# A change to a kernel

A Trainium2 kernel in raw Bass. Each change is traced through the code before it is run; then its result is given, and at the end why.

## The inputs

From the reference program:

~~~python
D_MODEL = 1024
BATCH = 1
SEQ = 512
DEPTH = 1
DEC_BATCH = 8
DEC_SEQ = 8
PAST_LEN = 1024
PAGE_SIZE = 128
POOL_WIDTH = D_MODEL // 2
POOL_WINDOWS = (2, 4, 8, 16)
POOL_GROUPS = len(POOL_WINDOWS)
POOL_GROUP_WIDTH = POOL_WIDTH // POOL_GROUPS
POOL_STATE = max(POOL_WINDOWS) - 1
HEAD_DIM = 64
N_HEADS = (D_MODEL - POOL_WIDTH) // HEAD_DIM
N_KV = 2
REP = N_HEADS // N_KV
NSA_WIDTH = N_HEADS * HEAD_DIM
KV_WIDTH = N_KV * HEAD_DIM
L_CMP = 32
STRIDE = 16
L_SEL = 64
TOP_N = 16
WINDOW = 512
N_BUCKETS = 32
MAX_DIST = 128
D_FF = ((8 * D_MODEL // 3 + 127) // 128) * 128
IN_WIDTH = POOL_WIDTH + NSA_WIDTH + 6 * KV_WIDTH + 3 * N_HEADS
ALPHA = (2.0 * DEPTH) ** 0.25
BETA = (8.0 * DEPTH) ** -0.25
Q_BLOCK = 64
LN_EPS = 1e-5
NEG = -1e30
kernel_name = "hymba_pool_nsa_macaron_decode_step"
~~~

The reference program's inputs, by name, type and shape:

~~~text
x_prompt: float32 [1, 512, 1024]
x_sample: float32 [8, 8, 1024]
c_prompt: float32 [1, 1024]
c_sample: float32 [8, 1024]
cache_k_cmp: float32 [1, 80, 128, 2, 64]
cache_v_cmp: float32 [1, 80, 128, 2, 64]
cache_k_slc: float32 [1, 80, 128, 2, 64]
cache_v_slc: float32 [1, 80, 128, 2, 64]
page_table: int32 [8, 8]
state_k_win: float32 [1, 8, 512, 2, 64]
state_v_win: float32 [1, 8, 512, 2, 64]
state_pool: float32 [1, 8, 15, 512]
w_ada: float32 [1, 1024, 9216]
b_ada: float32 [1, 9216]
ln_gain: float32 [1, 3, 1024]
ln_bias: float32 [1, 3, 1024]
w_ffn1_in: float32 [1, 1024, 5632]
w_ffn1_out: float32 [1, 2816, 1024]
w_ffn2_in: float32 [1, 1024, 5632]
w_ffn2_out: float32 [1, 2816, 1024]
w_in: float32 [1, 1024, 1816]
w_phi_k1: float32 [1, 2048, 64]
w_phi_k2: float32 [1, 64, 64]
w_phi_v1: float32 [1, 2048, 64]
w_phi_v2: float32 [1, 64, 64]
cmp_pos: float32 [1, 32, 64]
w_pool: float32 [1, 4, 128, 128]
pool_scale: float32 [1, 512]
w_out: float32 [1, 1024, 1024]
rel_bias: float32 [8, 32]
~~~

## The kernel

This version passes the check below. Parts that the changes do not touch are left out, as marked.

~~~python
from contextlib import ExitStack
import numpy as np
import concourse.bass as bass
from concourse import mybir
F32 = mybir.dt.float32
F32R = mybir.dt.float32r
I32 = mybir.dt.int32
ALU = mybir.AluOpType
ACT = mybir.ActivationFunctionType
AX = mybir.AxisListType
P = 128
D = 1024
KT = D // P
TP = 512
NB = 8
NI = 8
TS = NB * NI
T = TP + TS
HT = T // 2
NC = 1 + NB
TT, NT = 96, T // 96
FF = 2816
FT = FF // P
# ... lines 24 to 27 left out
LC, STR = 32, 16
CP = (TP - LC) // STR + 1
# ... lines 30 to 34 left out
ALPHA = 2.0 ** 0.25
# ... lines 36 to 41 left out
BTW = EOFF + PAST + NI
BWW = EOFF + WIN + NI
WCH = KT * P
# ... lines 45 to 51 stand in the diff
    CH0[_n], SL0[_n] = _c, tuple(_s)
    _c, _s = _c + _k, [_s[0] + _a, _s[1] + _b]
NCHUNK = _c
PV_BADA, PV_G, PV_B, PV_PS = 0, 72, 96, 120
PV_N = 124
SHIFT = (0, 24, 48)
SCALE = (8, 32, 56)
GATE = (16, 40, 64)
ACOL = 256
ADA_PRE, ADA_IN, ADA_OUT = 8, FT, 36 - 8 - FT
# ... lines 62 to 67 left out
def build(nc, x_prompt, x_sample, c_prompt, c_sample, cache_k_cmp, cache_v_cmp, cache_k_slc, cache_v_slc,
# ... lines 69 to 73 left out
    ds = bass.ds
    with ExitStack() as ctx:
        def sb(name, shape, dt=F32, where=ctx):
            return where.enter_context(nc.sbuf_tensor(name, shape, dt))
        def sem(name):
            return ctx.enter_context(nc.semaphore(name))
        XT = sb("XT", [P, KT, T])
        RAW = sb("RAW", [P, 2, WCH])
        over_w = ExitStack()
        WH = sb("WH", [P, 2, WCH], F32R, over_w)
        WL = sb("WL", [P, 2, WCH], F32R, over_w)
        over_w.close()
        AR3 = sb("AR3", [P, 4 * WCH])
        AW = sb("AW", [P, 2, WCH])
        ADA = sb("ADA", [P, 72, NC])
        PV = sb("PV", [P, PV_N])
        CT = sb("CT", [P, KT, 32])
        SEL = sb("SEL", [P, NC])
        IDN = sb("IDN", [P, P])
        ONE = sb("ONE", [P, P])
        EPSC = sb("EPSC", [P, 1])
        IX = sb("IX", [1, NB * NPG], I32)
        T2 = sb("T2", [P, 2, T])
# ... lines 97 to 100 left out
        MU = sb("MU", [P, T])
# ... lines 102 to 104 left out
        over = ExitStack()
        UH = sb("UH", [P, KT, T], F32R, over)
        UL = sb("UL", [P, KT, T], F32R, over)
# ... lines 108 to 113 stand in the diff
        def carve(ar, size, sizes):
            at, out = 0, {}
            for name, n in sizes:
                out[name] = ar[:, at:at + n]
                at += n
            assert at <= size, (at, size)
            return out
        v0 = carve(AR1, AR1N, [("XN", 5 * D), ("CN", D), ("CSL", D), ("PVN", P), ("TAB", NBKT), ("BT", BTW), ("BW", BWW),
                               ("AP", (ADA_PRE - 1) * KT * ACOL)])
        AP = v0["AP"].rearrange("p (s n) -> p s n", n=KT * ACOL)
# ... lines 124 to 127 left out
        ps = ctx.enter_context(nc.psum_tensor("ps", [P, 8, 512], F32))
        BTD = nc.dram_tensor("bt_dram", [NH, BTW], F32, kind="Internal").ap()
        BWD = nc.dram_tensor("bw_dram", [NH, BWW], F32, kind="Internal").ap()
        raw_full = [sem("raw_full0"), sem("raw_full1")]
        hi_done = sem("hi_done")
        split_done = sem("split_done")
        chunk_mm = sem("chunk_mm")
        slot_free = [sem("slot_free0"), sem("slot_free1")]
# ... lines 136 to 140 left out
        hh_done = sem("hh_done")
        hl_done = sem("hl_done")
# ... lines 143 to 164 left out
        ln_out = sem("ln_out")
        u32_ready = sem("u32_ready")
        us_ready = sem("us_ready")
# ... lines 168 to 187 stand in the diff
            return ap.rearrange("p (h t) -> p h t", h=2)
        def tile_at(tensor, m):
            return tensor[:, ds(m, 1), :].rearrange("p a (h t) -> p (a h) t", h=2)
        def load_chunk(sp, n, slot, parts):
            sp.wait_ge(split_done, n + 1)
            for dst, src in parts:
                sp.dma_start(dst, src).then_inc(raw_full[slot], 16)
        DMAS = {"ffn1_in": 1, "ffn1_out": 1, "w_in": 2, "w_out": 3, "ffn2_in": 1, "ffn2_out": 1}
        RF0 = {}
# ... lines 197 to 204 left out
        def hi(act, n, slot, full):
            act.wait_ge(raw_full[slot], full)
            act.wait_ge(chunk_mm, n + 1)
            nc.scalar.activation(WH[:, slot, :], RAW[:, slot, :], ACT.Copy).then_inc(hi_done, 1)
        def lo(dve, n, slot):
            dve.wait_ge(hi_done, n + 1)
            nc.vector.tensor_tensor(WL[:, slot, :], RAW[:, slot, :], WH[:, slot, :].bitcast(F32),
                                    ALU.subtract).then_inc(split_done, 1)
# ... lines 213 to 234 left out
        def product(pe, n, wslot, uslot, k0, nk, RH, RL, first, last, made=None, hook=None):
# ... lines 236 to 255 left out
        def split_args(ph, j, it=None, per=0):
            n = CH0[ph] + j
            slot = n % 2
            k = (j - (slot - CH0[ph]) % 2) // 2
            full = landed(ph, slot, k)
            if it is not None:
                n = n + it * per
                full = full + it * (16 * DMAS[ph] * (per // 2))
            return n, slot, full
        AFTER = ("ffn1_in", "w_in", "ffn2_in")
        UCNT = (0, 1, 3)
        def mod_dve(m, i):
# ... lines 268 to 278 left out
            nc.vector.tensor_tensor(us, us, sh, ALU.add).then_inc(u32_ready, 1)
        def mod_lo(dve, m, i):
            dve.wait_ge(uh_done, KT * UCNT[i] + m + 1)
            nc.vector.tensor_tensor(UL[:, m, :], T2[:, m % 2, :], UH[:, m, :].bitcast(F32),
                                    ALU.subtract).then_inc(u_split, 1)
        def mod_hi(act, m, i):
            act.wait_ge(u32_ready, KT * i + m + 1)
# ... lines 286 to 292 stand in the diff
            for j in range(NT):
                mm = nc.tensor.matmul(ps[0:TT, bank, col + j:col + j + 1], src[:, j * TT:(j + 1) * TT], ONE[:, 0:1],
# ... lines 295 to 301 left out
        def pivot_sums(pe, i):
            pe.wait_ge(stat_in, PIVOT_SUM(i))
            token_sums(RS, 4, 0).then_inc(stat_mm, 1)
        def pivot_spread(pe, i):
            pe.wait_ge(stat_in, PIVOT(i))
            token_spread(PIV, 6).then_inc(stat_mm, 1)
        def part_sums(pe, i):
            pe.wait_ge(stat_in, Z_SUM(i))
            token_sums(RS, 4, 0)
        def ln_pe(pe, i):
            pe.wait_ge(sq_summed, i + 1)
            token_sums(SQS[i][:, 0, :], 4, NT).then_inc(stat_mm, 1)
            pe.wait_ge(stat_in, Z_LAST(i))
            token_sums(XT[:, KT - 1, :], 5, 0).then_inc(stat_mm, 1)
            pe.wait_ge(slot_free[0], SL0[f"ln{i}"][0] + 1)
            pe.wait_ge(sq_ready, KT * (i + 1))
            token_sums(SQS[i][:, KT - 1, :], 0, 0).then_inc(stat_mm, 1)
            pe.wait_ge(stat_in, MEAN(i))
            token_spread(MUS, 6).then_inc(stat_mm, 1)
            pe.wait_ge(stat_in, RSTD(i))
            token_spread(RSV, 4).then_inc(stat_mm, 1)
# ... lines 323 to 329 left out
        def squares(act, i, m0, m1):
            for m in range(m0, m1):
                act.wait_ge(dev_ready, KT * i + m + 1)
                nc.scalar.activation(SQS[i][:, m, :], SQS[i][:, m, :], ACT.Square).then_inc(sq_ready, 1)
        def residual_last(dve, i, gate, count):
# ... lines 335 to 347 left out
        def ln_dve(dve, i, mod):
# ... lines 349 to 362 left out
            nc.vector.scalar_tensor_tensor(out=VAR, in0=ps[0:TT, 0, 0:NT], scalar=1.0 / D, in1=REST,
                                           op0=ALU.mult, op1=ALU.add).then_inc(var_ready, 1)
            nc.vector.drain()
            dve.sem_inc(slot_free[0], 1)
            dve.wait_ge(sd_ready, i + 1)
            nc.vector.reciprocal(RSV, SDV).then_inc(stat_in, 1)
            def center(m):
                nc.vector.tensor_tensor(tok2(XT[:, m, :]), tok2(XT[:, m, :]), BMU, ALU.subtract)
# ... lines 371 to 378 stand in the diff
                if m < KT:
                    if m >= 2:
                        nc.vector.drain()
# ... lines 382 to 405 stand in the diff
                                     scale=ADA[:, SCALE[mod] + m, 0:1]).then_inc(xn_read, 1)
                act.wait_ge(us_ready, KT * (mod - 1) + m + 1)
                act.wait_ge(xn_read, KT * (mod - 1) + m + 1)
                nc.scalar.activation(UH[:, m, :], T2[:, m % 2, :], ACT.Copy).then_inc(uh_done, 1)
        def ln_pool(pool, i, mod):
# ... lines 411 to 416 left out
            def modulated(m):
                pool.wait_ge(normed, KT * i + m + 1)
                if m >= 2:
                    pool.wait_ge(u_split, KT * UCNT[mod] + m - 1)
                xs = XT[:, m, TP:T].rearrange("p (b t) -> p b t", b=NB)
                us = T2[:, m % 2, TP:T].rearrange("p (b t) -> p b t", b=NB)
                sc = ADA[:, SCALE[mod] + m, 1:NC].unsqueeze(2).to_broadcast([P, NB, NI])
                sh = ADA[:, SHIFT[mod] + m, 1:NC].unsqueeze(2).to_broadcast([P, NB, NI])
# ... lines 425 to 437 stand in the diff
            buf = T2[:, 0, :]
            nc.vector.tensor_tensor(buf[:, 0:HT].unsqueeze(1), ps[:, 2 * s:2 * s + 1, 0:HT],
# ... lines 440 to 442 left out
            nc.vector.tensor_tensor(buf[:, TP:T].rearrange("p (b t) -> p b t", b=NB),
                                    ps[:, 2 * s + 1, TP - HT:HT].rearrange("p (b t) -> p b t", b=NB),
                                    g[:, 0, 1:NC].unsqueeze(2).to_broadcast([P, NB, NI]),
                                    ALU.mult).then_inc(slot_free[s], 1)
# ... lines 447 to 451 left out
        def ffn_pe(pe, i):
            a, b = f"ffn{i}_in", f"ffn{i}_out"
            def in_body(it, first):
                for j in range(4):
                    s = j % 2
                    if not first or j > 1:
                        pe.wait_ge(slot_free[s], SL0[a][s] + 1 + it * 2 + j // 2)
# ... lines 459 to 464 stand in the diff
                            ada_part(pe, n, j // 2, 0)
                            ada_part(pe, n, j // 2, 1)
                            ada_add(pe, n - 1, 1 - j // 2, 4, it * (4 * NC) + (j // 2) * 2 * NC)
            in_body(0, True)
            with pe.Fori(1, FT // 2) as it:
# ... lines 470 to 475 stand in the diff
                    pe.wait_ge(slot_free[s], SL0[b][s] + 1 + it)
                    k0 = 0
                    n = it * 2 + (s + ADA_PRE + ADA_IN)
                    for c, nk in enumerate(OUTK):
                        j = 3 * s + c
                        product(pe, CH0[b] + it * 6 + j, (CH0[b] + j) % 2, s, k0, nk, HH, HL, c == 0, c == 2)
                        k0 += nk
                        if ada and c == 1:
                            ada_part(pe, n, s, 0)
                            ada_part(pe, n, s, 1)
                    if ada:
# ... lines 487 to 493 stand in the diff
                k0 = 0
                for c, nk in enumerate(OUTK):
                    j = 3 * s + c
# ... lines 497 to 512 stand in the diff
            for j in range(4):
# ... lines 514 to 533 stand in the diff
            if i == 1 and j == 2:
                ada_copy(act, it * 2 + ADA_PRE, 0, 1)
            f = it * 2 + j // 2
            if j % 2 == 0:
                act.wait_ge(chunk_mm, CH0[a] + it * 4 + (j + 3))
# ... lines 539 to 545 stand in the diff
            if nxt:
                lo(dve, *nxt)
            f = it * 2 + j // 2
            if j % 2 == 1:
                dve.wait_ge(slot_free[0], SL0[a][0] + 2 + it * 2 + j // 2)
                dve.wait_ge(chunk_mm, CH0[a] + it * 4 + (j + 3))
# ... lines 552 to 559 stand in the diff
                in_dve(dve, i, a, 0, j, split_args(a, j + 1)[:2] if j else None)
            with dve.Fori(1, FT // 2 - 1) as it:
                for j in range(4):
                    n, s, _f = split_args(a, j + 1, it, 4)
                    in_dve(dve, i, a, it, j, (n, s))
# ... lines 565 to 607 stand in the diff
            col = (it * 2 + j // 2) * P + (j % 2) * FF
            load_chunk(sp, CH0[a] + it * 4 + j, slot,
                       [(RAW[:, slot, :].rearrange("p (k n) -> p k n", k=KT),
# ... lines 611 to 617 stand in the diff
                        ffn_in_load(sp, 1, 0, j, w1)
# ... lines 619 to 621 left out
            with sp.Fori(1 if i == 1 else 0, FT // 2) as it:
                for j in range(4):
                    ffn_in_load(sp, i, it, j, w1)
# ... lines 625 to 630 stand in the diff
                    c = j % 3
                    k0, nk = sum(OUTK[:c]), OUTK[c]
                    load_chunk(sp, CH0[b] + it * 6 + j, slot,
                               [(RAW[:, slot, 0:nk * P].rearrange("p (k n) -> p k n", k=nk),
                                 w2v[:, k0:k0 + nk, ds((it * 2 + j // 3) * P, P)])])
# ... lines 636 to 646 stand in the diff
            sp.dma_start(AW[:, half, :].rearrange("p (k n) -> p k n", k=4),
                         wav[:, 4 * half:4 * half + 4, ds(n * ACOL, ACOL)]).then_inc(ada_full[half], 16)
        def ada_part(pe, n, odd, half, pre=None):
            if half == 0:
                pe.wait_ge(ada_s, n + 1)
            if pre is None:
                pe.wait_ge(ada_full[half], (n - ADA_PRE) * 16 + 16)
                src = AW[:, half, :]
            else:
                pe.wait_ge(apre_full[n], 16)
                src = pre[:, half * 4 * ACOL:(half + 1) * 4 * ACOL]
# ... lines 658 to 662 left out
        def ada_add(pe, n, odd, bank, col, src=T2[:, 1, 0:2 * ACOL]):
# ... lines 664 to 668 left out
        def ada_copy(act, n, odd, late, dst=T2[:, 1, 0:2 * ACOL]):
# ... lines 670 to 687 left out
        def ada_evac_in(dve):
            dve.wait_ge(ada_sum, 2 + ADA_PRE + 1 + ADA_IN)
            ada_evac(2 * ADA_PRE, 4, 2 * NC, 2 * ADA_IN)
            nc.vector.tensor_scalar(ADA[:, SCALE[1]:SCALE[1] + 8, :], ADA[:, SCALE[1]:SCALE[1] + 8, :], 1.0, None, ALU.add)
            nc.vector.tensor_scalar(ADA[:, GATE[0]:GATE[0] + 8, :], ADA[:, GATE[0]:GATE[0] + 8, :], 0.5, None, ALU.mult)
            nc.vector.drain()
            ada_fold(1)
        def ada_evac_out(dve):
            dve.wait_ge(ada_sum, 2 + ADA_PRE + 1 + ADA_IN + ADA_OUT)
            ada_evac(2 * (ADA_PRE + ADA_IN), 5, 0, 2 * ADA_OUT)
            nc.vector.tensor_scalar(ADA[:, SCALE[2]:SCALE[2] + 8, :], ADA[:, SCALE[2]:SCALE[2] + 8, :], 1.0, None, ALU.add)
            nc.vector.tensor_scalar(ADA[:, GATE[2]:GATE[2] + 8, :], ADA[:, GATE[2]:GATE[2] + 8, :], 0.5, None, ALU.mult)
            nc.vector.drain()
            ada_fold(2)
# ... lines 702 to 707 left out
        QT = v1["QT"].rearrange("p (m t) -> p m t", m=15)
        NAT = v1["NAT"].rearrange("p (t n) -> p t n", t=5)
        NATP = v1["PX"][:, 0:1024].rearrange("p (t n) -> p t n", t=2)
        MKC, MVC, MKS, MVS, MKW, MVW, MG = 8, 9, 10, 11, 12, 13, 14
# ... lines 712 to 1487 left out
        NMX, SUM, WGT = MU[:, 0:8], MU[:, 16:24], MU[:, 32:40]
# ... lines 1489 to 1491 left out
        BV = MU[:, 144:146]
# ... lines 1493 to 1530 left out
        SSUM, WS = RS[:, 512:514], RS[:, 514:516]
        NMA, NMB, NMS, NMW = (RS[:, 516 + k:517 + k] for k in range(4))
# ... lines 1533 to 1557 left out
        FILLS = [("K", 0, k) for k in range(6)] + [("K", 1, k) for k in range(6)]
# ... lines 1559 to 1579 left out
        def ring_evac(eng, f, dst, n, cols, scale=None):
# ... lines 1581 to 1762 left out
        def compress_evac(eng, kv, q):
            for b in range(NB):
# ... lines 1765 to 1767 left out
                for g in range(NG):
                    dst = KT8[64 * q:64 * q + 64, g, b]
                    src = ps[64 * g:64 * g + 64, 2 * (b % 2) + q, :].rearrange("p (j l) -> p l j", l=8)
# ... lines 1771 to 1775 left out
        def compress_gelu(act, kv):
# ... lines 1777 to 1783 left out
            nc.scalar.activation(HG[:, NB * CS:NB * CS + CP], ps[:, 6 + kv, 0:CP], ACT.Gelu_apprx_tanh,
                                 bias=BV[:, kv:kv + 1]).then_inc(hg_ready, 1)
        block = ctx.enter_context(nc.Block())
        @block.sync
        def _(sp):
# ... lines 1789 to 1805 left out
                        ffn_in_load(sp, 1, 0, j, w_ffn1_in)
# ... lines 1807 to 1819 stand in the diff
            nc.gpsimd.memset(IDN[:, :], 0.0)
# ... lines 1821 to 1864 left out
            pool.dma_start(BWD, BW[0:NH, :]).then_inc(bt_out, 16)
# ... lines 1866 to 1872 stand in the diff
            act.sem_inc(ada_s, 2)
            act.wait_ge(c_in, 32)
            nc.scalar.activation(CSL[0:NC, :], CN[0:NC, :], ACT.Silu).then_inc(c_silu, 1)
            act.wait_ge(c_t, 1)
            act.wait_ge(consts, 1)
            nc.scalar.activation(CT[:, :, 0:NC], ps[:, 6, 0:KT * NC].rearrange("p (k c) -> p k c", c=NC),
                                 ACT.Copy).then_inc(ct_ready, 1)
# ... lines 1880 to 1904 left out
            ln_act(act, 0, 1)
# ... lines 1906 to 1914 stand in the diff
            pe.sem_inc(ada_mm, 2)
# ... lines 1916 to 1954 left out
            ln_pe(pe, 0)
# ... lines 1956 to 1987 stand in the diff
            dve.sem_inc(hl_done, 1)
            dve.sem_inc(kt_d, 2)
            dve.sem_inc(slot_free[0], 1)
            dve.sem_inc(slot_free[1], 1)
# ... lines 1992 to 2019 left out
            ln_dve(dve, 0, 1)
# ... lines 2021 to 2029 stand in the diff
        'cmp_pos', 'w_pool', 'pool_scale', 'w_out', 'rel_bias']
_KVP, _KVS, _KVW = (1, 1, TP, NG, DH), (1, NB, NI, NG, DH), (1, NB, WIN, NG, DH)
# ... lines 2032 to 2044 left out
    for i, (shape, dtype) in enumerate(_OUTS):
# ... lines 2046 to 2050 left out
~~~

## The check

Each version is built for the chip and then run in the instruction-level simulator with its race detector on. The run must end, and the outputs must be finite and agree with the reference within bounds. A version can fail by a data race, a semaphore race, a deadlock, NaN or inf, wrong values, a read of memory that it has not written, or a refusal by the build. The simulator fills memory that was never written with NaN and refuses most reads of bytes that still belong to an earlier tile. The race detector takes semaphore waits and drains, with what follows from them, as order. Queue order serves between TensorE's matmuls and transposes, except in the row-tile case below; on another engine it does not order a compute instruction's write after an earlier compute instruction's read, whatever the distance. It also counts as data races, when nothing orders them, two engines on one PSUM bank and 32-partition quadrant, reads included; two matmuls from different row tiles of one tiling mode into one bank and quadrant; and two Pool instructions in which different Q7 cores both read or both write the same 16 partitions, the cores being counted from each operand's start partition. A wait on an engine's compute instruction covers its earlier compute instructions. Most reads of SBUF or PSUM bytes last written under another tensor's name are refused, padding included.

## Change 1, to the kernel above

~~~diff
--- before.py
+++ after.py
@@ -45,7 +45,7 @@
 OUTK = (8, 7, 7)
 PHASES = [("setup", 0, 4, 4), ("ffn1_in", 2 * FT, FT, FT), ("ffn1_out", 3 * KT, 4, 4), ("ln0", 0, 1, 0),
           ("w_in", 15, 8, 7), ("w_out", 8, 4, 4), ("ln1", 0, 1, 0), ("ffn2_in", 2 * FT, FT, FT),
-          ("ffn2_out", 3 * KT, 4, 4), ("ln2", 0, 1, 0), ("y", 0, 3, 2)]
+          ("ffn2_out", 2 * FT, 0, 0)]
 CH0, SL0 = {}, {}
 _c, _s = 0, [0, 0]
 for _n, _k, _a, _b in PHASES:
@@ -108,6 +108,10 @@
         HH = sb("HH", [P, FT, T], F32R, over)
         HL = sb("HL", [P, FT, T], F32R, over)
         over.close()
+        over2 = ExitStack()
+        sb("under_h", [P, 2 * KT * T], F32, over2)
+        H2 = sb("H2", [P, FT, 2 * T], F32R, over2)
+        over2.close()
         AR2N, AR1N = 2 * KT * T, 2 * FT * T
         AR2 = sb("AR2", [P, AR2N])
         AR1 = sb("AR1", [P, AR1N])
@@ -168,20 +172,8 @@
         xn_read = sem("xn_read")
         uh_done = sem("uh_done")
         u_split = sem("u_split")
-        y_t = [sem("y_t0"), sem("y_t1")]
-        y_a, y_d = sem("y_a"), sem("y_d")
+        y_done, y_pool = sem("y_done"), sem("y_pool")
         y_out = sem("y_out")
-        YN = AR1[:, 0:5 * D].rearrange("p (t n) -> p t n", t=5)
-        def y_bank(t, half):
-            return ((0, 1, 2, 3, 2), (0, 1, 6, 7, 3))[half][t]
-        def y_evac(eng, t, half):
-            n = P if t < 4 else TS
-            eng.wait_ge(y_t[half], t + 1)
-            dst, src = YN[0:n, t, half * 512:half * 512 + 512], ps[0:n, y_bank(t, half), :]
-            if eng is nc.scalar:
-                nc.scalar.activation(dst, src, ACT.Copy).then_inc(y_a, 1)
-            else:
-                nc.vector.tensor_copy(dst, src).then_inc(y_d, 1)
         def psv(s):
             return ps[:, 2 * s:2 * s + 2, 0:HT]
         def tok2(ap):
@@ -286,7 +278,7 @@
             nc.scalar.activation(UH[:, m, :], T2[:, m % 2, :], ACT.Copy).then_inc(uh_done, 1)
         SQA = AR2[:, 0:KT * T].rearrange("p (m t) -> p m t", m=KT)
         SQB = AR1[:, AR1N - KT * T:AR1N].rearrange("p (m t) -> p m t", m=KT)
-        SQS = (SQA, SQB, SQA)
+        SQS = (SQA, SQB)
         PIV, ZA, QA, MUS, DEV, REST, VAR, SDV, RSV = (STT[:, q * NT:(q + 1) * NT] for q in range(9))
         BMU, BRS = ps[:, 6:8, 0:HT], ps[:, 4:6, 0:HT]
         def token_sums(src, bank, col):
@@ -371,8 +363,7 @@
             dve.wait_ge(stat_mm, MEAN_BC(i))
             center(0)
             center(1)
-            if mod is not None:
-                lo(dve, *split_args(AFTER[mod], 1)[:2])
+            lo(dve, *split_args(AFTER[mod], 1)[:2])
             dve.wait_ge(stat_mm, RSTD_BC(i))
             nc.vector.drain()
             for m in range(KT + 1):
@@ -382,24 +373,15 @@
                     nc.vector.tensor_tensor(tok2(XT[:, m, :]), tok2(XT[:, m, :]), BRS, ALU.mult).then_inc(normed, 1)
                     if m + 2 < KT:
                         center(m + 2)
-                if mod is not None and m >= 1:
+                if m >= 1:
                     mod_lo(dve, m - 1, mod)
         def ln_act(act, i, mod):
             squares(act, i, KT - 1, KT)
             act.wait_ge(var_ready, i + 1)
             nc.scalar.activation(SDV, VAR, ACT.Sqrt, bias=EPSC[0:TT, :]).then_inc(sd_ready, 1)
-            if mod is not None:
-                hi(act, *split_args(AFTER[mod], 1))
+            hi(act, *split_args(AFTER[mod], 1))
             for m in range(KT):
                 act.wait_ge(normed, KT * i + m + 1)
-                if mod is None:
-                    nc.scalar.activation(XT[:, m, :], XT[:, m, :], ACT.Identity,
-                                         bias=PV[:, PV_B + 8 * i + m:PV_B + 8 * i + m + 1],
-                                         scale=PV[:, PV_G + 8 * i + m:PV_G + 8 * i + m + 1]).then_inc(ln_out, 1)
-                    if m == KT // 2:
-                        y_evac(act, 0, 0)
-                        y_evac(act, 1, 0)
-                    continue
                 if m >= 2:
                     act.wait_ge(u_split, KT * UCNT[mod] + m - 1)
                 nc.scalar.activation(T2[:, m % 2, 0:TP], XT[:, m, 0:TP], ACT.Identity, bias=ADA[:, SHIFT[mod] + m, 0:1],
@@ -425,13 +407,12 @@
                 nc.gpsimd.tensor_tensor(us, xs, sc, ALU.mult)
                 pool.drain()
                 nc.gpsimd.tensor_tensor(us, us, sh, ALU.add).then_inc(us_ready, 1)
-            if mod is not None:
-                for m in range(KT):
-                    modulated(m)
-                for m in range(KT):
-                    pool.wait_ge(xn_read, KT * (mod - 1) + m + 1)
-                    nc.gpsimd.tensor_scalar(XT[:, m, :], XT[:, m, :], PV[:, PV_G + 8 * i + m:PV_G + 8 * i + m + 1],
-                                            PV[:, PV_B + 8 * i + m:PV_B + 8 * i + m + 1], ALU.mult, ALU.add).then_inc(ln_out, 1)
+            for m in range(KT):
+                modulated(m)
+            for m in range(KT):
+                pool.wait_ge(xn_read, KT * (mod - 1) + m + 1)
+                nc.gpsimd.tensor_scalar(XT[:, m, :], XT[:, m, :], PV[:, PV_G + 8 * i + m:PV_G + 8 * i + m + 1],
+                                        PV[:, PV_B + 8 * i + m:PV_B + 8 * i + m + 1], ALU.mult, ALU.add).then_inc(ln_out, 1)
         def residual(dve, m, s, gate, count):
             dve.wait_ge(chunk_mm, count)
             g = ADA[:, ds(m + GATE[gate], 1), :]
@@ -459,6 +440,8 @@
                         product(pe, CH0[a] + it * 4 + j, (CH0[a] + j) % 2, s, 0, KT, UH, UL, True, True)
                     elif j == 0 and i == 2:
                         first_pair(pe, a, KT * 3)
+                    if i == 2 and first and j == 1:
+                        gate_rows_pe(pe)
                     if i == 1:
                         n = it * 2 + (j // 2 + ADA_PRE)
                         if j % 2 == 1:
@@ -470,6 +453,9 @@
                 in_body(it, False)
             if i == 1:
                 ada_add(pe, ADA_PRE + ADA_IN - 1, 1, 4, 2 * ADA_IN * NC)
+            else:
+                tokens_pe(pe)
+                return
             pe.wait_ge(hl_done, FT * i + 1)
             def out_body(it, ada):
                 for s in range(2):
@@ -487,7 +473,7 @@
                         ada_add(pe, n, s, 5, it * (4 * NC) + s * 2 * NC)
             assert ADA_OUT // 2 == KT // 2 - 1
             with pe.Fori(0, KT // 2 - 1) as it:
-                out_body(it, i == 1)
+                out_body(it, True)
             it = KT // 2 - 1
             for s in range(2):
                 pe.wait_ge(slot_free[s], SL0[b][s] + 1 + it)
@@ -497,16 +483,18 @@
                     product(pe, CH0[b] + it * 6 + j, (CH0[b] + j) % 2, s, k0, nk, HH, HL, c == 0, c == 2)
                     k0 += nk
                     if j == 0:
-                        pivot_sums(pe, 2 * i - 2)
+                        pivot_sums(pe, 0)
                     elif j == 1:
-                        pivot_spread(pe, 2 * i - 2)
+                        pivot_spread(pe, 0)
                     elif j == 4:
-                        part_sums(pe, 2 * i - 2)
+                        part_sums(pe, 0)
         def ffn_act(act, i):
             a, b = f"ffn{i}_in", f"ffn{i}_out"
             hi(act, *split_args(a, 2))
             for j in range(4):
                 in_act(act, i, a, 0, j, split_args(a, j + 1) if j > 1 else None)
+                if i == 2 and j == 1:
+                    gate_rows_act(act)
             with act.Fori(1, FT // 2 - 1) as it:
                 for j in range(4):
                     in_act(act, i, a, it, j, split_args(a, j + 1, it, 4))
@@ -514,20 +502,23 @@
                 q = 4 * (FT // 2 - 1) + j
                 ph, k = next_chunk(a, q)
                 in_act(act, i, a, FT // 2 - 1, j, split_args(ph, k))
+            if i == 2:
+                tokens_act(act)
+                return
             assert ADA_OUT // 2 == KT // 2 - 1
             with act.Fori(0, KT // 2 - 1) as it:
                 for j in range(6):
                     hi(act, *split_args(b, j + 1, it, 6))
-                    if i == 1 and j % 3 == 1:
+                    if j % 3 == 1:
                         ada_copy(act, it * 2 + (j // 3 + ADA_PRE + ADA_IN), j // 3, 1)
             for j in range(6):
                 nxt = next_chunk(b, 6 * (KT // 2 - 1) + j)
                 if nxt:
                     hi(act, *split_args(*nxt))
                 if j == 2:
-                    squares(act, 2 * i - 2, 0, 4)
+                    squares(act, 0, 0, 4)
                 elif j == 3:
-                    squares(act, 2 * i - 2, 4, KT - 1)
+                    squares(act, 0, 4, KT - 1)
         def in_act(act, i, a, it, j, nxt):
             if nxt:
                 hi(act, *nxt)
@@ -539,7 +530,8 @@
                 nc.scalar.activation(tok2(MU[:, :]), psv(0), ACT.Silu).then_inc(slot_free[0], 1)
             else:
                 act.wait_ge(slot_free[1], SL0[a][1] + 2 + it * 2 + j // 2)
-                nc.scalar.activation(HH[:, ds(f, 1), :], T2[:, 0, :].unsqueeze(1), ACT.Copy).then_inc(hh_done, 1)
+                dst = HH[:, ds(f, 1), :] if i == 1 else H2[:, ds(f, 1), 0:T]
+                nc.scalar.activation(dst, T2[:, 0, :].unsqueeze(1), ACT.Copy).then_inc(hh_done, 1)
             if i == 1 and j == 3:
                 ada_copy(act, it * 2 + (ADA_PRE + 1), 1, 1)
         def in_dve(dve, i, a, it, j, nxt):
@@ -552,8 +544,14 @@
                 dve.wait_ge(hl_done, FT * (i - 1) + 1 + f)
                 nc.vector.tensor_tensor(tok2(T2[:, 0, :]), tok2(MU[:, :]), psv(1), ALU.mult).then_inc(slot_free[1], 1)
                 dve.wait_ge(hh_done, FT * (i - 1) + 1 + f)
-                nc.vector.tensor_tensor(HL[:, ds(f, 1), :], T2[:, 0, :].unsqueeze(1),
-                                        HH[:, ds(f, 1), :].bitcast(F32), ALU.subtract).then_inc(hl_done, 1)
+                if i == 1:
+                    nc.vector.tensor_tensor(HL[:, ds(f, 1), :], T2[:, 0, :].unsqueeze(1),
+                                            HH[:, ds(f, 1), :].bitcast(F32), ALU.subtract).then_inc(hl_done, 1)
+                else:
+                    nc.vector.tensor_tensor(H2[:, ds(f, 1), T:T + TS], T2[:, 0, TP:T].unsqueeze(1),
+                                            H2[:, ds(f, 1), TP:T].bitcast(F32), ALU.subtract)
+                    nc.vector.tensor_tensor(H2[:, ds(f, 1), T + TS:2 * T], T2[:, 0, 0:TP].unsqueeze(1),
+                                            H2[:, ds(f, 1), 0:TP].bitcast(F32), ALU.subtract).then_inc(hl_done, 1)
         def ffn_dve(dve, i):
             a, b = f"ffn{i}_in", f"ffn{i}_out"
             for j in range(4):
@@ -565,43 +563,42 @@
             for j in range(4):
                 n, s, _f = split_args(*next_chunk(a, 4 * (FT // 2 - 1) + j))
                 in_dve(dve, i, a, FT // 2 - 1, j, (n, s))
-            if i == 1:
-                ada_evac_in(dve)
+            if i == 2:
+                tokens_dve(dve)
+                return
+            ada_evac_in(dve)
             nc.vector.memset(RS[:, :], 0.0)
             nc.vector.drain()
-            if i == 2:
-                dve.wait_ge(ln_out, 2 * KT)
             def out_body(it, nxts):
                 for s in range(2):
                     for c in range(3):
                         nx = nxts(3 * s + c)
                         if nx:
                             lo(dve, nx[0], nx[1])
-                    residual(dve, it * 2 + s, s, 0 if i == 1 else 2, CH0[b] + it * 6 + (3 * s + 2 + 3))
+                    residual(dve, it * 2 + s, s, 0, CH0[b] + it * 6 + (3 * s + 2 + 3))
                 nc.vector.drain()
             with dve.Fori(0, KT // 2 - 1) as it:
                 out_body(it, lambda j: split_args(b, j + 1, it, 6))
             nc.vector.drain()
             dve.sem_inc(stat_in, 1)
-            it, q = KT // 2 - 1, 2 * i - 2
+            it, q = KT // 2 - 1, 0
             for j in range(6):
                 nxt = next_chunk(b, 6 * it + j)
                 if nxt:
                     lo(dve, *split_args(*nxt)[:2])
                 if j == 0:
-                    if i == 1:
-                        ada_evac_out(dve)
+                    ada_evac_out(dve)
                     pivot_dve(dve, q, KT - 2)
                 elif j == 2:
                     deviations(dve, q, 0, 4)
-                    residual(dve, KT - 2, 0, 0 if i == 1 else 2, CH0[b] + it * 6 + (2 + 3))
+                    residual(dve, KT - 2, 0, 0, CH0[b] + it * 6 + (2 + 3))
                     nc.vector.drain()
                     dve.sem_inc(stat_in, 1)
                 elif j == 3:
                     deviations(dve, q, 4, KT - 1)
                     nc.vector.tensor_scalar(XT[:, KT - 1, :], XT[:, KT - 1, :], ALPHA, None, ALU.mult)
                     nc.vector.drain()
-            residual_last(dve, q, 0 if i == 1 else 2, CH0[b] + it * 6 + (5 + 3))
+            residual_last(dve, q, 0, CH0[b] + it * 6 + (5 + 3))
         def ffn_in_load(sp, i, it, j, w1):
             a = f"ffn{i}_in"
             slot = (CH0[a] + j) % 2
@@ -611,7 +608,6 @@
                          w1[0].rearrange("(k p) n -> p k n", p=P)[:, :, ds(col, P)])])
         def ffn_sp(sp, i, w1, w2):
             a, b = f"ffn{i}_in", f"ffn{i}_out"
-            w2v = w2[0].rearrange("(k p) n -> p k n", p=P)
             if i == 1:
                 for j in range(4):
                     if j >= 2:
@@ -625,6 +621,10 @@
                     if i == 1 and j % 2 == 1:
                         ada_load(sp, it * 2 + (j // 2 + ADA_PRE), 0)
                         ada_load(sp, it * 2 + (j // 2 + ADA_PRE), 1)
+            if i == 2:
+                tokens_sp(sp, w2)
+                return
+            w2v = w2[0].rearrange("(k p) n -> p k n", p=P)
             def out_body(it, ada):
                 for j in range(6):
                     slot = (CH0[b] + j) % 2
@@ -636,11 +636,307 @@
                     if ada and j % 3 == 1:
                         ada_load(sp, it * 2 + (j // 3 + ADA_PRE + ADA_IN), 0)
                         ada_load(sp, it * 2 + (j // 3 + ADA_PRE + ADA_IN), 1)
-            if i == 1:
-                with sp.Fori(0, ADA_OUT // 2) as it:
-                    out_body(it, True)
-            with sp.Fori(ADA_OUT // 2 if i == 1 else 0, KT // 2) as it:
+            with sp.Fori(0, ADA_OUT // 2) as it:
+                out_body(it, True)
+            with sp.Fori(ADA_OUT // 2, KT // 2) as it:
                 out_body(it, False)
+        UNITS = (0, 4, 1, 2, 3)
+        EARLY, LATE = UNITS[:3], UNITS[3:]
+        OBANK = {0: (4, 5), 1: (6, 7), 4: (4, 4), 2: (2, 3), 3: (0, 1)}
+        XA = AR2[:, 0:KT * T]
+        BC = carve(AR2[:, KT * T:AR2N], KT * T, [("gate", D), ("gain", D), ("bias", D), ("gate_s", 512), ("gain_s", 512),
+                                                 ("bias_s", 512)])
+        GROWS = nc.dram_tensor("gate_rows_dram", [NC, D], F32, kind="Internal").ap()
+        NMT, SUMT, SQT, SDT, RST = (MU[:, 8 * q:8 * q + 5] for q in range(5))
+        NMR = MU[:, 40:41]
+        TMP = T2[:, :, :].rearrange("p a n -> p (a n)")
+        def early_columns(f):
+            return AR1[:, 2 * T * f:2 * T * (f + 4)].rearrange("p (k n) -> p k n", k=4)[:, :, 0:256]
+        JUNK = early_columns(0)
+        HSUM = AW[:, 0, :].rearrange("p (h n) -> p h n", h=2)
+        PAIR = MU[:, 64:128]
+        aw_full = sem("aw_full")
+        gt_t, gt_rows, gt_out, bc_in = sem("gt_t"), sem("gt_rows"), sem("gt_out"), sem("bc_in")
+        hs_read, hs_mm, pair_made = sem("hs_read"), sem("hs_mm"), sem("pair_made")
+        xa_t, xa_ready = sem("xa_t"), sem("xa_ready")
+        tok_mm, tok_read = sem("tok_mm"), sem("tok_read")
+        sum_s, sq_s, pair_mm = sem("sum_s"), sem("sq_s"), sem("pair_mm")
+        nm_ready, sdt_ready = sem("nm_ready"), sem("sdt_ready")
+        nmr_ready, xn_done = sem("nmr_ready"), sem("xn_done")
+        def unit(ap, t):
+            return ap[:, t * D:t * D + (D if t < 4 else 512)]
+        def xa2(t):
+            return unit(XA, t).rearrange("p (h n) -> p h n", n=512)
+        def spread_row(name, t):
+            return BC[name if t < 4 else name + "_s"]
+        def obanks(t):
+            return ps[:, OBANK[t][0]:OBANK[t][1] + 1, :]
+        def gate_rows_pe(pe):
+            for m in range(KT):
+                mm = nc.tensor.transpose(ps[0:NC, 4 + m // 4, (m % 4) * P:(m % 4 + 1) * P], ADA[:, GATE[2] + m, :], IDN[:, :])
+            mm.then_inc(gt_t, 1)
+        def gate_rows_act(act):
+            act.wait_ge(gt_t, 1)
+            nc.scalar.activation(AW[0:NC, 0, :].rearrange("p (h n) -> p h n", h=2), ps[0:NC, 4:6, :], ACT.Copy).then_inc(gt_rows, 1)
+        def tokens_pool(pool):
+            pool.wait_ge(gt_rows, 1)
+            pool.dma_start(GROWS, AW[0:NC, 0, :]).then_inc(gt_out, 16)
+            pool.wait_ge(gt_out, 16)
+            pool.wait_ge(chunk_mm, CH0["ffn2_out"] + 2)
+            pool.dma_start(BC["gate"].unsqueeze(1), bass.AP(GROWS.tensor, 0, [[0, P], [D, 1], [1, D]])).then_inc(bc_in, 16)
+            for name, src in (("gain", ln_gain), ("bias", ln_bias)):
+                at = 2 * D
+                pool.dma_start(BC[name].unsqueeze(1), bass.AP(src.tensor, at, [[0, P], [D, 1], [1, D]])).then_inc(bc_in, 16)
+                for h in range(2):
+                    pool.dma_start(BC[name + "_s"][64 * h:64 * h + 64].unsqueeze(1),
+                                   bass.AP(src.tensor, at + 512 * h, [[0, 64], [D, 1], [1, 512]])).then_inc(bc_in, 16)
+            for h in range(2):
+                for b in range(NB):
+                    pool.dma_start(BC["gate_s"][64 * h + NI * b:64 * h + NI * b + NI].unsqueeze(1),
+                                   bass.AP(GROWS.tensor, (1 + b) * D + 512 * h, [[0, NI], [D, 1], [1, 512]])).then_inc(bc_in, 16)
+        BC_LOADS = 1 + 2 * 3 + 2 * NB
+        def raw_at(j):
+            slot, turn = (CH0["ffn2_out"] + j % 3) % 2, 16 * (j // 3 + 1)
+            if j % 3 < 2:
+                return RAW[:, slot, :], raw_full[slot], RF0["ffn2_out"][slot] + turn
+            return AW[:, 1, :], aw_full, turn
+        def tokens_sp(sp, w2):
+            n0 = CH0["ffn2_out"]
+            for j in range(2 * FT):
+                dst, full, _count = raw_at(j)
+                sp.wait_ge(split_done, n0 + j + 1 if j < 2 else n0 + j)
+                k = j % FT
+                sp.dma_start(dst, w2[0, k * P:(k + 1) * P, :]).then_inc(full, 16)
+        def tokens_hi(act, j):
+            n = CH0["ffn2_out"] + j
+            src, full, count = raw_at(j)
+            act.wait_ge(full, count)
+            if j - 2 == FT - 1:
+                act.wait_ge(tok_mm, len(EARLY))
+            else:
+                act.wait_ge(chunk_mm, n + 1 if j - 2 < FT - 1 else n)
+            nc.scalar.activation(WH[:, n % 2, :], src, ACT.Copy).then_inc(hi_done, 1)
+        def tokens_lo(dve, j):
+            n = CH0["ffn2_out"] + j
+            dve.wait_ge(hi_done, n + 1)
+            nc.vector.tensor_tensor(WL[:, n % 2, :], raw_at(j)[0], WH[:, n % 2, :].bitcast(F32), ALU.subtract).then_inc(split_done, 1)
+        def tokens_pe(pe):
+            n0, b = CH0["ffn2_out"], "ffn2_out"
+            def part(j, t, q):
+                k, w = j % FT, (n0 + j) % 2
+                W = (WH, WH, WL)[q]
+                if t == 4 and q == 1:
+                    return None
+                if q == 2:
+                    pe.wait_ge(split_done, n0 + j + 3)
+                at = TP if t == 4 else t * P + (T + TS if q == 1 else 0)
+                src = H2[:, k, at:at + P]
+                for h in range(2):
+                    out = ps[:, OBANK[t][h] if t < 4 else h, :]
+                    mm = nc.tensor.matmul(out, src, W[:, w, h * 512:(h + 1) * 512], start=(k == 0 and q == 0),
+                                          stop=(k == FT - 1 and q == 2))
+                return mm
+            def turn_x(f):
+                t, h = XUNIT[f]
+                if f >= 2:
+                    pe.wait_ge(xa_ready, f - 1)
+                if t < 4:
+                    for q in range(4):
+                        mm = nc.tensor.transpose(ps[:, 2 + f % 2, q * P:(q + 1) * P], XT[:, 4 * h + q, t * P:(t + 1) * P], IDN[:, :])
+                else:
+                    for h in range(2):
+                        for q in range(4):
+                            mm = nc.tensor.matmul(ps[64 * h:64 * h + 64, 2 + f % 2, q * P:(q + 1) * P], XT[:, 4 * h + q, TP:T],
+                                                  IDN[:, :], start=True, stop=True)
+                mm.then_inc(xa_t, 1)
+            def pair_sums(src, col):
+                for h in range(2):
+                    mm = nc.tensor.matmul(ps[64 * h:64 * h + 64, 5, col:col + 1], PAIR, src, start=True, stop=True)
+                mm.then_inc(pair_mm, 1)
+            pe.wait_ge(slot_free[0], SL0[b][0] + 1)
+            for j in range(2 * FT):
+                k, units = j % FT, (EARLY, LATE)[j // FT]
+                pe.wait_ge(hi_done, n0 + j + 1)
+                if j < FT:
+                    pe.wait_ge(hl_done, FT + 2 + k)
+                if j == FT:
+                    pe.wait_ge(xa_ready, len(XFILLS))
+                if j < 2 * FT - 2 and k < FT - 1:
+                    for q in range(3):
+                        for t in units:
+                            if j == FT and q == 0 and t == 3:
+                                pe.wait_ge(hs_read, 1)
+                            mm = part(j, t, q)
+                    mm.then_inc(chunk_mm, 1)
+                elif k == FT - 1 and j < FT:
+                    for t in units:
+                        for q in range(3):
+                            mm = part(j, t, q)
+                        mm.then_inc(tok_mm, 1)
+                elif k == FT - 1:
+                    for t in units:
+                        for c in (j - 1, j):
+                            for q in range(3):
+                                mm = part(c, t, q)
+                        mm.then_inc(tok_mm, 1)
+                if j in XFILLS:
+                    if j == XFILLS[0]:
+                        pe.wait_ge(ln_out, 2 * KT)
+                        pe.wait_ge(slot_free[1], SL0[b][1] + 1)
+                    turn_x(XFILLS.index(j))
+                elif j == FT + 2:
+                    pe.wait_ge(tok_read, 1)
+                    pe.wait_ge(pair_made, 1)
+                    for h in range(2):
+                        mm = nc.tensor.matmul(ps[64 * h:64 * h + 64, 4, :], PAIR, HSUM[:, h, :], start=True, stop=True)
+                    mm.then_inc(hs_mm, 1)
+                elif j == FT + 7:
+                    pe.wait_ge(sum_s, 1)
+                    pair_sums(SUMT[:, 4:5], 0)
+                elif j == FT + 11:
+                    pe.wait_ge(sq_s, 1)
+                    pair_sums(SQT[:, 4:5], 1)
+        XFILLS = [2 + 2 * f for f in range(9)]
+        XUNIT = [(t, h) for t in UNITS for h in range(2 if t < 4 else 1)]
+        def tokens_act(act):
+            for j in range(1, 2 * FT):
+                if j == FT + 1:
+                    act.wait_ge(tok_mm, 2)
+                    nc.scalar.activation(HSUM, ps[:, 0:2, :], ACT.Copy).then_inc(hs_read, 1)
+                tokens_hi(act, j)
+                if j - 1 in XFILLS:
+                    f = XFILLS.index(j - 1)
+                    t, h = XUNIT[f]
+                    act.wait_ge(xa_t, f + 1)
+                    nc.scalar.activation(xa2(t)[:, h, :], ps[:, 2 + f % 2, :], ACT.Copy, scale=ALPHA).then_inc(xa_ready, 1)
+                if j == FT + 3:
+                    squares_at(act, 0)
+                elif j == FT + 5:
+                    squares_at(act, 2)
+                elif j == FT + 10:
+                    squares_at(act, 1)
+                elif j == FT + 13:
+                    act.wait_ge(pair_mm, 2)
+                    deviation_at(act, 1, ps[:, 5, 1:2])
+            squares_at(act, 3)
+            act.wait_ge(nmr_ready, 1)
+            nc.scalar.activation(ytile(2), quarters(unit(XA, 2)), ACT.Identity, bias=NMR, scale=RST[:, 2:3]).then_inc(xn_done, 1)
+            squares_at(act, 4)
+        MEANS = (0, 2, 1, 3, 4)
+        def squares_at(act, u):
+            t = UNITS[u]
+            act.wait_ge(nm_ready, MEANS.index(u) + 1)
+            if t < 4:
+                nc.scalar.activation(JUNK, unit(XA, t).rearrange("p (k n) -> p k n", k=4), ACT.Square, bias=NMT[:, t:t + 1],
+                                     accum_out=SQT[:, t:t + 1])
+                act.drain()
+                deviation_at(act, u, SQT[:, t:t + 1])
+            else:
+                nc.scalar.activation(JUNK[:, 0:2, :], unit(XA, t).rearrange("p (k n) -> p k n", k=2), ACT.Square,
+                                     bias=NMT[:, t:t + 1], accum_out=SQT[:, t:t + 1]).then_inc(sq_s, 1)
+        def deviation_at(act, u, src):
+            t = UNITS[u]
+            nc.scalar.activation(SDT[:, t:t + 1], src, ACT.Sqrt, bias=EPSC[:, :], scale=1.0 / D).then_inc(sdt_ready, 1)
+        def tokens_dve(dve):
+            for j in range(1, 2 * FT):
+                if j == FT + 1:
+                    dve.wait_ge(xa_ready, len(XFILLS))
+                    dve.wait_ge(bc_in, 16 * BC_LOADS)
+                    gated(dve, 0)
+                tokens_lo(dve, j)
+                if j == 2:
+                    nc.vector.tensor_tensor(PAIR, IDN[:, 0:64], IDN[:, 64:P], ALU.add).then_inc(pair_made, 1)
+                elif j == FT + 1:
+                    summed(dve, 0)
+                elif j == FT + 2:
+                    gated(dve, 2)
+                    summed(dve, 2)
+                elif j == FT + 5:
+                    dve.wait_ge(hs_mm, 1)
+                    gated(dve, 1)
+                    summed(dve, 1)
+                elif j == FT + 9:
+                    dve.wait_ge(pair_mm, 1)
+                    mean_at(1, ps[:, 5, 0:1])
+                elif j in (FT + 7, FT + 11, FT + 15):
+                    u = {FT + 7: 0, FT + 11: 2, FT + 15: 1}[j]
+                    rstd_at(dve, u, (1, 3, 2)[u])
+                    scaled(nc.vector, u)
+                    nc.vector.drain()
+                    shifted(nc.vector, u)
+            gated(dve, 3)
+            summed(dve, 3)
+            for h in range(2):
+                gated(dve, 4, h)
+            rstd_at(dve, 3, 4)
+            nc.vector.tensor_tensor(NMR, NMT[:, 2:3], RST[:, 2:3], ALU.mult).then_inc(nmr_ready, 1)
+            summed(dve, 4)
+            nc.vector.drain()
+            scaled(nc.vector, 4)
+            rstd_at(dve, 4, 5)
+            for h in range(2):
+                shifted(nc.vector, 4, h)
+            dve.wait_ge(xn_done, 1)
+            nc.vector.tensor_tensor(y2(1), y2(1), b2("gain", 1), ALU.mult)
+            nc.vector.drain()
+            nc.vector.tensor_tensor(y2(1), y2(1), b2("bias", 1), ALU.add).then_inc(y_done, 1)
+        def gated(dve, u, h=None):
+            t = UNITS[u]
+            n = 2 if t < 4 else 1
+            if not h:
+                nc.vector.drain()
+            if u != 1:
+                dve.wait_ge(tok_mm, u + 1)
+            out, src, g = (TMP[:, 0:n * 512].rearrange("p (h n) -> p h n", h=n), obanks(t),
+                           spread_row("gate", t).rearrange("p (h n) -> p h n", h=n))
+            if h is not None:
+                out, src, g = out[:, h], src[:, h], g[:, h]
+            nc.vector.tensor_tensor(out, src, g, ALU.mult).then_inc(tok_read, 1)
+        def summed(dve, u):
+            t = UNITS[u]
+            nc.vector.drain()
+            x = unit(XA, t)
+            z = nc.vector.tensor_tensor_reduce(out=x, in0=TMP[:, 0:x.shape[1]], in1=x, scale=1.0, scalar=0.0, op0=ALU.add, op1=ALU.add,
+                                               accum_out=SUMT[:, t:t + 1])
+            if t == 4:
+                z.then_inc(sum_s, 1)
+                return
+            nc.vector.drain()
+            mean_at(u, SUMT[:, t:t + 1])
+        def mean_at(u, src):
+            t = UNITS[u]
+            nc.vector.tensor_scalar(NMT[:, t:t + 1], src, -1.0 / D, None, ALU.mult).then_inc(nm_ready, 1)
+        def rstd_at(dve, u, count):
+            t = UNITS[u]
+            dve.wait_ge(sdt_ready, count)
+            nc.vector.reciprocal(RST[:, t:t + 1], SDT[:, t:t + 1])
+            nc.vector.drain()
+        def quarters(ap):
+            return ap.rearrange("p (k n) -> p k n", n=256)
+        def ytile(t):
+            if t not in (2, 3):
+                return quarters(unit(XA, t))
+            return early_columns(4 * (t - 1))
+        def scaled(eng, u):
+            t = UNITS[u]
+            eng.scalar_tensor_tensor(out=ytile(t), in0=quarters(unit(XA, t)), scalar=NMT[:, t:t + 1],
+                                     in1=quarters(spread_row("gain", t)), op0=ALU.add, op1=ALU.mult)
+        def shifted(eng, u, h=None):
+            t = UNITS[u]
+            x, b = ytile(t), quarters(spread_row("bias", t))
+            if h is not None:
+                x, b = x[:, 2 * h:2 * h + 2, :], b[:, 2 * h:2 * h + 2, :]
+            eng.scalar_tensor_tensor(out=x, in0=x, scalar=RST[:, t:t + 1], in1=b, op0=ALU.mult,
+                                     op1=ALU.add).then_inc(y_done, 1)
+        def y2(h):
+            return ytile(2)[:, 2 * h:2 * h + 2, :]
+        def b2(name, h):
+            return quarters(BC[name])[:, 2 * h:2 * h + 2, :]
+        def tail_pool(pool):
+            pool.wait_ge(xn_done, 1)
+            nc.gpsimd.tensor_tensor(y2(0), y2(0), b2("gain", 0), ALU.mult)
+            pool.drain()
+            nc.gpsimd.tensor_tensor(y2(0), y2(0), b2("bias", 0), ALU.add).then_inc(y_pool, 1)
         wav = w_ada[0].rearrange("(k p) n -> p k n", p=P)
         def ada_load(sp, n, half):
             sp.wait_ge(ada_mm, n * 2 + (half + 1))
@@ -1807,13 +2103,16 @@
             ffn_sp(sp, 1, w_ffn1_in, w_ffn1_out)
             attn_sp(sp)
             ffn_sp(sp, 2, w_ffn2_in, w_ffn2_out)
-            for t, half, done, count in ((0, 0, y_a, 1), (1, 0, y_a, 2), (2, 0, y_d, 1), (3, 0, y_d, 2), (4, 0, y_d, 3),
-                                         (0, 1, y_a, 3), (1, 1, y_d, 4), (2, 1, y_a, 4), (3, 1, y_d, 5), (4, 1, y_a, 5)):
+            for done, count, t, h in ((y_done, 1, 0, None), (y_done, 2, 1, None), (y_done, 3, 4, 0), (y_done, 3, 4, 1),
+                                      (y_done, 4, 3, 0), (y_pool, 1, 2, 0), (y_done, 5, 3, 1), (y_done, 6, 2, 1)):
                 sp.wait_ge(done, count)
                 dst = y_p[0, t * P:(t + 1) * P, :] if t < 4 else y_s.rearrange("b t n -> (b t) n")
-                sp.dma_start(dst[:, half * 512:half * 512 + 512],
-                             YN[0:P if t < 4 else TS, t, half * 512:half * 512 + 512]).then_inc(y_out, 16)
-            sp.wait_ge(y_out, 10 * 16)
+                src, dst = ytile(t), dst.rearrange("r (k n) -> r k n", n=256)
+                if h is not None:
+                    dst = dst[:, 2 * h:2 * h + 2, :]
+                    src = src[64 * h:64 * h + 64] if t == 4 else src[:, 2 * h:2 * h + 2, :]
+                sp.dma_start(dst, src).then_inc(y_out, 16)
+            sp.wait_ge(y_out, 8 * 16)
             final_waits(sp)
         @block.gpsimd
         def _(pool):
@@ -1866,7 +2165,8 @@
             ln_pool(pool, 0, 1)
             attn_pool(pool)
             ln_pool(pool, 1, 2)
-            ln_pool(pool, 2, None)
+            tokens_pool(pool)
+            tail_pool(pool)
         @block.scalar
         def _(act):
             act.sem_inc(kt_a, 2)
@@ -1906,9 +2206,6 @@
             attn_act(act)
             ln_act(act, 1, 2)
             ffn_act(act, 2)
-            ln_act(act, 2, None)
-            for t in (0, 2, 4):
-                y_evac(act, t, 1)
         @block.tensor
         def _(pe):
             pe.sem_inc(chunk_mm, 2)
@@ -1956,32 +2253,6 @@
             attn_pe(pe)
             ln_pe(pe, 1)
             ffn_pe(pe, 2)
-            ln_pe(pe, 2)
-            for s in range(2):
-                pe.wait_ge(slot_free[s], SL0["y"][s] + 1)
-            def y_tile(t, m):
-                n = P if t < 4 else TS
-                return nc.tensor.transpose(ps[0:n, y_bank(t, m // 4), (m % 4) * P:(m % 4 + 1) * P],
-                                           XT[:, m, t * P:t * P + n], IDN[:, :])
-            for m in range(KT):
-                pe.wait_ge(ln_out, 2 * KT + m + 1)
-                for t in range(2 if m in (4, 5) else 4):
-                    if m == 4:
-                        pe.wait_ge(y_a, t + 1)
-                    if m == 6 and t >= 2:
-                        y_tile(t, 4)
-                        y_tile(t, 5)
-                    mm = y_tile(t, m)
-                    if m % 4 == 3:
-                        mm.then_inc(y_t[m // 4], 1)
-            pe.wait_ge(y_d, 1)
-            for k in range(4):
-                mm = y_tile(4, k)
-            mm.then_inc(y_t[0], 1)
-            pe.wait_ge(y_d, 2)
-            for k in range(4, KT):
-                mm = y_tile(4, k)
-            mm.then_inc(y_t[1], 1)
         @block.vector
         def _(dve):
             dve.sem_inc(split_done, 2)
@@ -2021,9 +2292,6 @@
             attn_dve(dve)
             ln_dve(dve, 1, 2)
             ffn_dve(dve, 2)
-            ln_dve(dve, 2, None)
-            for t, half in ((2, 0), (3, 0), (4, 0), (1, 1), (3, 1)):
-                y_evac(dve, t, half)
 _INS = ['x_prompt', 'x_sample', 'c_prompt', 'c_sample', 'cache_k_cmp', 'cache_v_cmp', 'cache_k_slc', 'cache_v_slc',
         'page_table', 'state_k_win', 'state_v_win', 'state_pool', 'w_ada', 'b_ada', 'ln_gain', 'ln_bias',
         'w_ffn1_in', 'w_ffn1_out', 'w_ffn2_in', 'w_ffn2_out', 'w_in', 'w_phi_k1', 'w_phi_k2', 'w_phi_v1', 'w_phi_v2',
~~~

### Trace

1. Hunks in order.
- PHASES: `ffn2_out` becomes 44 chunks with no slots; `ln2` and `y` go.
- New `under_h` and `H2` [P, 22, 1152] F32R, allocated in a closed stack before `AR2` and `AR1`.
- `y_t`, `y_a`, `y_d`, `YN`, `y_evac` go; `y_done`, `y_pool` come.
- `SQS` loses its third entry; the `mod is None` branches of `ln_dve`, `ln_act`, `ln_pool` go.
- `ffn_pe`: `gate_rows_pe` (banks 4, 5) in the first body; `tokens_pe` for i=2.
- `ffn_act`, `in_act`: `gate_rows_act`, `tokens_act`; the hi part goes to `H2[:, f, 0:T]`.
- `in_dve`, `ffn_dve`: lo parts go to `H2[:, f, T:2T]`; `tokens_dve`.
- `ffn_sp`: `tokens_sp`.
- Large block: `XA`, `BC` in `AR2`; `JUNK`, `ytile(2)`, `ytile(3)` in `AR1`; `HSUM` in `AW`; statistics and `PAIR` in `MU`; `TMP` in `T2`; new semaphores; all 8 banks.
- Tails: eight output DMAs; `tokens_pool`, `tail_pool`; old layer-norm and transpose tails removed.

2. Space and aliasing. With T=576, `under_h` has 9216 elements, the size of `AR2`, and `H2` has 25344, the size of `AR1`; the peak does not grow. `BC` needs 3·1024+3·512=4608=KT·T. `XA` unit 4 ends at 4608. `H2` row f equals `AR1[2Tf:2T(f+1)]`. PE reads `H2` only where `in_act` and `in_dve` wrote under that name: for t=4, q=0 columns 512..639 are hi samples plus lo samples.

3. Ring counts, n0=CH0["ffn2_out"]. `chunk_mm` and `split_done` start at 2. `RAW` slot for j%3<2, `AW[:,1]` otherwise, so buffer j was last used by j−3. `split_done >= n0+j` means lo of chunk n0+j−3 is done. Closed. `tokens_hi` j=22 waits `chunk_mm >= n0+23` (chunks 0..20 done); j=23 waits `tok_mm >= 3` (chunk 21); j=24 waits n0+24 (chunk 22); j=43 waits n0+43, reached by chunk 41, the last to increment. Chunk j=0 is split by the generic `next_chunk` path; its lines, and `RF0`, are left out.

4. Banks. EARLY units use 4,5 (t=0), 0,1 (t=4), 6,7 (t=1). Each group has `start` only at k=0, q=0 in its own bank. Banks 4,5 were read by `gate_rows_act`, which precedes the `hi_done` increments PE waits on. Bank 0,1: `slot_free[0] >= SL0+1` covers the last Silu. Banks 2,3: `slot_free[1]` precedes `turn_x(0)`, `xa_ready >= f-1` guards reuse, and `xa_ready >= 9` precedes LATE. Bank 0,1 for t=3 waits `hs_read`. Bank 4 at j=24 waits `tok_read >= 1`, which also frees bank 5 for `pair_sums`. ACT reads `ps[:,5,1:2]` after `pair_mm >= 2`; the DVE read of column 0 precedes `nm_ready` 3, hence `sq_s`, hence the second `pair_sums`. No two engines meet on a bank.

5. `PAIR = MU[:, 64:128]`, written by DVE at j=2. Last `MU` users are the Silu and the DVE multiply, followed by a wait on `hh_done`, which stands behind `slot_free[1]`. Ordered.

6. `HSUM` overwrites `AW[:,0]`, which the `GROWS` DMA read. Does anything order them? ACT writes at j=23. Pool waits `gt_out` before the `bc_in` loads, and DVE waits `bc_in` at j=23 before `gated(0)`. The ACT copy comes before `tokens_hi(23)` and within `tokens_act` has waited only on `tok_mm >= 2`, `xa_t`, `chunk_mm` and the `raw_full`/`aw_full` loads. Those trace to PE, to SP, and to DVE up to `split_done` of chunk 21 or so, all before DVE's `bc_in` wait. PE waits `ln_out >= 16` from Pool, but those increments come before `tokens_pool`. No printed line carries `gt_out` to ACT before `nc.scalar.activation(HSUM, ...)`. The DMA read of `AW[0:9,0,:]` and this write are an unordered write after read, however far apart.

7. `JUNK` is `AR1` rows 0..3, columns 0:256, the bytes of `H2[:, 0..3, 0:256]`. PE reads those for t=0,1 in chunks 0..3; `squares_at(0)` follows `tok_mm >= 3`. LATE reads columns 256..511 and 896..1151, disjoint. Successive `JUNK` writes are separated by `act.drain()`, except u=1: it has no drain, but `pair_mm >= 2` follows `sq_s`. `ytile(2)`, `ytile(3)` in rows 4..11 are written under `AR1` before being read.

8. DVE neighbours. `gated` drains, `summed` drains, so `TMP` reuse is ordered. In the tail: `rstd_at(3)` drains before `NMR`. `summed(4)` ends with `mean_at`, then a drain, then `scaled(4)`. `rstd_at(4)` drains before `shifted`. `scaled(u)` at j=29 writes `XA` in place after ACT's Square, ordered by `sdt_ready`. `sdt_ready` order: u=0→1, u=2→2, u=1→3, u=3→4, u=4→5; the tuple `(1,3,2)[u]` matches. `scaled(4)` reads `XA` unit 3 while ACT reads it too; both read.

9. Deadlock check at j=23: DVE `gated(0)` needs `tok_mm >= 1`; PE chunk 21 needs `split_done >= n0+24`, lo(21), already issued. PE j=24 finishes needing lo(24), then `tok_read` 1, given at j=23. DVE `gated(2)` after lo(24) needs `tok_mm` 3. DVE after lo(27) waits `hs_mm`, issued after chunk 24. ACT after hi(25) waits `nm_ready` 1, given after lo(23). PE after j=29 waits `sum_s`, from DVE j=27. DVE j=31 waits `pair_mm` 1. ACT after hi(32) needs `nm_ready` 3; PE after j=33 needs `sq_s`; ACT after hi(35) needs `pair_mm` 2, needing chunk 33 and lo(33), which follows `rstd_at` only afterwards. No cycle.

10. `BC` loads overwrite `AR2[KT·T:]`, the bytes of `UL`; `chunk_mm >= n0+2` means all `ffn2_in` products are done. `bc_in` is waited at the full 16·23. `XA` writes over `UH` follow `xa_t`. `y_done` order (0, 1, 4, 3a, 3b, 2b) matches the SP table. `tail_pool` uses all 128 partitions from 0 with a drain. `gate_rows_pe` reads `ADA[:, 64+m]`, written by `ada_evac_out`, long covered through later DVE waits; earlier attention reads of banks 4,5 and earlier uses of `AW` lie in omitted lines. `BRS` in banks 4:6 is last read before `normed`, which precedes the `u_split` that `first_pair` is passed a count for; its body is left out.

11. Weighing. Counts, banks and names close. Step 6 does not: the `GROWS` DMA read of `AW[0:NC,0,:]` has its completion seen only by Pool and, through `bc_in`, by DVE at j=23, while the `HSUM` write issues on ACT without depending on DVE's j=23 work. Between a DMA and a later write by an engine the detector takes only waits and drains, with what follows from them, as order, so a data race on `AW` is forecast. A hidden chain in omitted lines is unlikely, since `tokens_pool` is followed only by `tail_pool`.

Verdict before the run: it fails with a data race (chance of passing: 22 in 100).

### Result

The version failed with a data race.

~~~text
RaceCondition: Single-core race (core 0)
WRITE(AW) without proper synchronization with prior op READ(AW) that updates gt_out to 16, but this WRITE only waited on gt_out >= 0. The prior op is SDMA packets on SWDGE queue 0 (qPoolDynamic) engines 0,1,2,3,4,5,6,7,8 (#147 on engine 0).
Prior Instruction I-3613 :  PL DMACopy wait:S[gt_rows]>=1 out=[dt.float32@gate_rows_dram_set:[[1024, 9], [1, 1024]]] in=[dt.float32@AW_set:[[2048, 9], [1, 1024]]] queue=qPoolDynamic mode=Copy oob_is_err=True cce_op=AluOpType.bypass single_packet=False ant_dge_precooked=False  update:S[gt_out]+=16
Current Instruction I-4810 : ACT Activation wait:S[tok_mm]>=2 out=[dt.float32@AW_set:[[2048, 128], [1, 1024]]] in=[dt.float32@ps_set:[[4096, 128], [1, 1024]], 0, 1, 0] func=ActivationFunctionType.Copy  update:S[hs_read]++1
Prior Instruction Traceback:
  File
~~~

## Trying a fix

Step 6 found it: the read updating `gt_out` to 16 is the `GROWS` DMA of `AW[0:NC, 0, :]`, I-3613; I-4810, waiting `tok_mm` >= 2, is the `HSUM` copy. ACT therefore needs `gt_out` >= 16 before that write. The traceback is cut.

~~~diff
--- before.py
+++ after.py
@@ -803,4 +803,5 @@
                 if j == FT + 1:
                     act.wait_ge(tok_mm, 2)
+                    act.wait_ge(gt_out, 16)
                     nc.scalar.activation(HSUM, ps[:, 0:2, :], ACT.Copy).then_inc(hs_read, 1)
                 tokens_hi(act, j)
~~~

With the wait, ACT sees the DMA's full 16 before `HSUM` overwrites its source. No cycle arises: the DMA needs only `gt_rows`, which ACT raises earlier, and Pool reaches it after `ln_pool(pool, 1, 2)`. `gt_out` has one increment, so a second waiter counts nothing wrong. `AW[:, 1, :]` is disjoint from this read. The remaining risk is a fault in the late units or the tail, which the run may not have reached; steps 7 to 9 close there on rereading. Chance of passing: 77 in 100.

The patched version passed the check.

The run confirms that waiting for `gt_out` >= 16 closes the race and that no later fault or deadlock shows in the simulator; the patched version was not run on a chip. The patch cures the fault with one wait. It gives up only the freedom of ACT to write `HSUM` before the `GROWS` DMA has ended, and keeps the rest of the change.

## Why change 1 failed

The rule is the check's: between a DMA and a later write by an engine, only waits and drains, with what follows from them, give order. `tok_mm >= 2` rests on `split_done >= n0 + 24`, lo of chunk 21, while DVE waits on `bc_in` only just before lo of chunk 23. Before the change neither the `GROWS` DMA nor the `HSUM` copy existed. The Trainium skill, "DMA: Bandwidth & Descriptors", states that the full 16 means all data has landed, so the source has been read.

On a chip the order is equally unguaranteed, and a late DMA would store `HSUM` values as gate rows; but the rest of `ffn2_in` and 22 further chunks lie between, so harm is unlikely in practice (not run).

The trace in hindsight. The forecast of the trace was right, and step 6 decided it.

Step 9 is false in "lo(33), which follows `rstd_at` only afterwards": lo(33) comes after the `rstd_at` of j = 29 (count 1) and before the one of j = 33 (count 2). The finding of no cycle stands.

Steps 3 and 10 rested on left-out lines (`next_chunk`, `RF0`, `first_pair`, earlier uses of banks 4, 5 and of `AW`), and step 2 assumed that `H2` lands on the bytes of `AR1`. The patched version passes the check, so none of these hides a fault that the simulator reports.

To carry over. When a change lets an engine write bytes that an earlier DMA reads as its source, under the same name or another, follow that DMA's completion semaphore to the engine that writes. A chain through a third engine counts only if that engine's wait comes before the increment that the writer depends on.
